# A change to a kernel

A Trainium2 kernel in Tile. Each change is traced through the code before it is run; then its result is given, and at the end why.

## The inputs

From the reference program:

~~~python
D_MODEL = 1024
BATCH = 1
SEQ = 512
DEPTH = 2
GRID_W = 64
CTX_LEN = 256
CONV_W = 512
CONV_K = 31
CONV_GROUPS = 8
RWKV_W = D_MODEL - CONV_W
HEAD = 64
N_HEADS = RWKV_W // HEAD
DECAY_RANK = 64
ICLR_RANK = 64
GATE_RANK = 160
SHIFT_K = 3
CONV_IN = 2 * CONV_W
RWKV_IN = 3 * RWKV_W + DECAY_RANK + ICLR_RANK + GATE_RANK
IN_COLS = CONV_IN + RWKV_IN
D_FF = -(-8 * D_MODEL // (3 * 256)) * 256
RMS_EPS = 1e-6
LN_EPS = 1e-5
GN_EPS = 64e-5
DECAY_SCALE = 0.606531
kernel_name = "hybrid_conformer_rwkv7_dit"
_drawn_inputs = setup_inputs
def setup_inputs(seed: int = 0) -> dict:
    key = jax.random.key(seed)
    ks = iter(jax.random.split(key, 40))
    def nrm(shape, scale):
        return jax.random.normal(next(ks), shape, jnp.float32) * scale
    L = DEPTH
    shift_base = jnp.array([0.25, 1.0, 0.25], jnp.float32)[None, :, None]
    return {
        "x": nrm((BATCH, SEQ, D_MODEL), 1.0),
        "c": nrm((BATCH, D_MODEL), 1.0),
        "ctx": nrm((BATCH, CTX_LEN, D_MODEL), 1.0),
        "c_ctx": nrm((D_MODEL,), 1.0),
        "ada_w": nrm((L, D_MODEL, 6 * D_MODEL), 0.5 * D_MODEL ** -0.5),
        "ada_b": nrm((L, 6 * D_MODEL), 0.02),
        "norm1_g": 1.0 + nrm((L, D_MODEL), 0.02),
        "norm2_g": 1.0 + nrm((L, D_MODEL), 0.02),
        "w_in": nrm((L, D_MODEL, IN_COLS), D_MODEL ** -0.5),
        "conv_w": nrm((L, CONV_K, CONV_W), CONV_K ** -0.5),
        "conv_b": nrm((L, CONV_W), 0.02),
        "cnorm_g": 1.0 + nrm((L, CONV_W), 0.02),
        "cnorm_b": nrm((L, CONV_W), 0.02),
        "shift_w": shift_base + nrm((L, SHIFT_K, RWKV_IN), 0.1),
        "decay_b0": jax.random.uniform(next(ks), (L, 2, RWKV_W), jnp.float32, -6.0, 0.0),
        "decay_up": nrm((L, 2, DECAY_RANK, RWKV_W), 0.5 * DECAY_RANK ** -0.5),
        "iclr_b0": nrm((L, 2, RWKV_W), 0.5),
        "iclr_up": nrm((L, 2, ICLR_RANK, RWKV_W), 0.5 * ICLR_RANK ** -0.5),
        "k_k": 0.85 + nrm((L, RWKV_W), 0.05),
        "k_a": 1.0 + nrm((L, RWKV_W), 0.05),
        "g_up": nrm((L, GATE_RANK, RWKV_W), GATE_RANK ** -0.5),
        "r_k": nrm((L, RWKV_W), 0.1),
        "gn_g": 1.0 + nrm((L, RWKV_W), 0.02),
        "gn_b": nrm((L, RWKV_W), 0.02),
        "w_out": nrm((L, D_MODEL, D_MODEL), D_MODEL ** -0.5),
        "ffn_wg": nrm((L, D_MODEL, D_FF), D_MODEL ** -0.5),
        "ffn_wu": nrm((L, D_MODEL, D_FF), D_MODEL ** -0.5),
        "ffn_wd": nrm((L, D_FF, D_MODEL), D_FF ** -0.5),
        "final_g": 1.0 + nrm((D_MODEL,), 0.02),
    }
def setup_inputs(seed=0):
    import zlib
    import numpy as np
    out = dict(_drawn_inputs(seed))
    spreads = {}
    factors = {'norm1_g': 5.126,
     'norm2_g': 18.586,
     'conv_b': 61.704,
     'cnorm_g': 200.0,
     'cnorm_b': 200.0,
     'decay_up': 6.745,
     'k_k': 83.153,
     'k_a': 14.927,
     'gn_g': 200.0,
     'gn_b': 200.0,
     'final_g': 7.297,
     'c_ctx': 4.996}
    for name, (base, spread) in spreads.items():
        noise = np.random.default_rng([zlib.crc32(name.encode()), seed]).standard_normal(out[name].shape)
        drawn = base * np.exp(spread * noise) if base else spread * noise
        out[name] = __import__('jax').numpy.asarray(drawn.astype(out[name].dtype))
    for name, factor in factors.items():
        out[name] = (out[name] * factor).astype(out[name].dtype)
    return out
~~~

## The kernel

This version passes the check below. Parts that the changes do not touch are left out, as marked.

~~~python
from contextlib import ExitStack
from itertools import chain as chain_
import numpy as np
import concourse.bass as bass
import concourse.tile as tile
from concourse import mybir
from concourse._compat import with_exitstack
F32 = mybir.dt.float32
F32R = mybir.dt.float32r
U8 = mybir.dt.uint8
AF = mybir.ActivationFunctionType
ALU = mybir.AluOpType
PSUM = bass.MemoryType.PSUM
D = 1024
SX, SC = 512, 256
T = SX + SC
DEPTH = 2
CONV_W, CONV_K = 512, 31
RW = 512
# ... lines 20 to 22 left out
C = 64
NCH = T // C
# ... lines 25 to 27 left out
PRM = {}
for _n, _w in (("ada_b", 48), ("n1", 8), ("n2", 8), ("conv_w", 4 * CONV_K), ("conv_b", 4), ("cn_g", 4),
               ("cn_b", 4), ("shift", 15 * 3), ("db", 8), ("ib", 8), ("k_k", 4), ("k_a", 4), ("r_k", 4),
               ("gn_g", 4), ("gn_b", 4)):
    PRM[_n] = (_o, _w)
    _o += _w
NPRM = _o
NCST = 128 * 4 + 2 + 256
O1 = 1024 + 3 * RW
WIN = [("wl", O1, 128)]
for _p in range(4):
    WIN += [(f"r{_p}", 1024 + 128 * _p, 128), (f"k{_p}", 1536 + 128 * _p, 128), (f"v{_p}", 2048 + 128 * _p, 128)]
# ... lines 40 to 45 stand in the diff
def _consts():
    ident = np.eye(128, dtype=np.float32)
    ones = np.full((128, 128), 1.0 / D, np.float32)
    blk = np.kron(np.eye(2), np.ones((64, 64))).astype(np.float32)
    cen = (np.eye(128) - blk / 64).astype(np.float32)
    sel = np.zeros((128, 2), np.float32)
    for j in range(4):
        sel[32 * j, 0] = sel[32 * j + 1, 1] = 1.0
    i, t = np.arange(64)[:, None], np.arange(64)[None, :]
    mb = np.concatenate([-1.0 * (i < t), 1.0 * (i <= t)], 1).astype(np.float32)
    mk = np.concatenate([i < t, i <= t], 1).astype(np.float32)
    gm = np.stack([np.concatenate([mk, mb], 0), np.concatenate([mb, mk], 0)], 1)
    gm = gm.reshape(128, 256)
    lm = []
    for s in LEVELS:
        low = ((i // (2 * s) == t // (2 * s)) & ((i // s) % 2 == 1) & ((t // s) % 2 == 0)).astype(np.float32)
        lm += [np.tile(low, (2, 1)), np.tile(low.T, (2, 1))]
    return np.ascontiguousarray(np.concatenate([ident, ones, blk, cen, sel, gm] + lm, 1))
def _cols(v):
    return v.reshape(-1, 128).T
def _pack(i):
    x = {}
    a = {k: np.asarray(v) for k, v in i.items()}
    x["xT"] = np.concatenate([a["x"][0], a["ctx"][0]], 0).T.reshape(8, 128, T)
    prm = np.zeros((128, DEPTH, NPRM), np.float32)
    for l in range(DEPTH):
# ... lines 72 to 77 left out
        put("n2", _cols(a["norm2_g"][l]))
        put("conv_w", a["conv_w"][l].reshape(CONV_K, 4, 128).transpose(2, 1, 0).reshape(128, -1))
# ... lines 80 to 83 left out
        for n in range(13):
            sh[:, n, :] = a["shift_w"][l][:, 128 * n:128 * n + 128].T
        for n in range(2):
            sh[:80, 13 + n, :] = a["shift_w"][l][:, 1664 + 80 * n:1744 + 80 * n].T
        put("shift", sh.reshape(128, 45))
        put("db", _cols(a["decay_b0"][l].reshape(-1)))
        put("ib", _cols(a["iclr_b0"][l].reshape(-1)))
        for n, s in (("k_k", "k_k"), ("k_a", "k_a"), ("r_k", "r_k"), ("gn_g", "gn_g"), ("gn_b", "gn_b")):
            put(n, _cols(a[s][l]))
    x["prm"] = prm.reshape(128, -1)
    x["cvec"] = np.stack([_cols(a["c"][0]), _cols(a["c_ctx"]), _cols(a["final_g"])], 2).reshape(128, 24)
    x["ada"] = a["ada_w"].reshape(DEPTH, 8, 128, 48, 128).transpose(0, 3, 2, 1, 4).reshape(DEPTH, 48, 128, 1024)
    w = a["w_in"].reshape(DEPTH, 8, 128, -1)
    x["win"] = np.concatenate(
        [w[..., c:c + n].transpose(0, 2, 1, 3).reshape(DEPTH, 128, 8 * n) for _, c, n in WIN], 2)
    lr = np.zeros((DEPTH, 4, 128, 2, 2, 128), np.float32)
    lr[:, :, 0:64, :, 0] = a["decay_up"].reshape(DEPTH, 2, 64, 4, 128).transpose(0, 3, 2, 1, 4)
# ... lines 101 to 107 stand in the diff
    f0, parts = 0, []
    for nf in FPARTS:
        parts.append(wd[:, f0:f0 + nf].transpose(0, 2, 3, 1, 4).reshape(DEPTH, 128, 8 * nf * 128))
        f0 += nf
    x["wd"] = np.concatenate(parts, 2)
# ... lines 113 to 126 stand in the diff
@with_exitstack
def net(ctx: ExitStack, tc: tile.TileContext, I, out):
    nc = tc.nc
    V, A, PE, G = nc.vector, nc.scalar, nc.tensor, nc.gpsimd
    cp = ctx.enter_context(tc.tile_pool(name="cp", bufs=1))
    lp = ctx.enter_context(tc.tile_pool(name="lp", bufs=1))
    hp = ctx.enter_context(tc.tile_pool(name="hp", bufs=16))
    wp = ctx.enter_context(tc.tile_pool(name="wp", bufs=WRAW))
    wh_p = ctx.enter_context(tc.tile_pool(name="wh", bufs=WRAW))
    pd = ctx.enter_context(tc.tile_pool(name="pd", bufs=3, space=PSUM))
    pw = ctx.enter_context(tc.tile_pool(name="pw", bufs=3, space=PSUM))
    pc_ = ctx.enter_context(tc.tile_pool(name="pc", bufs=2, space=PSUM))
    dr = ctx.enter_context(tc.tile_pool(name="dr", bufs=1, space=bass.MemoryType.DRAM))
    uid = [0]
    def nm(s):
        uid[0] += 1
        return f"{s}_{uid[0]}"
    tps = [None, None]
    def open_tmp(bufs):
        tps[0] = ExitStack()
        tps[1] = tps[0].enter_context(tc.tile_pool(name=nm("tp"), bufs=bufs))
    def tmp_(s="t"):
        return tps[1].tile([128, T], F32, tag="t", name=nm(s))
    xp = [None, None]
    def open_x(l):
        xp[0] = ExitStack()
        xp[1] = xp[0].enter_context(tc.tile_pool(name=f"x{l}", bufs=9))
    def close_x():
        xp[0].close()
    def xtile():
        return xp[1].tile([128, T], F32, tag="x", name=nm("x"))
    def bank(tag="w"):
        pool = {"d": pd, "w": pw, "c": pc_}[tag]
        return pool.tile([128, 512], F32, tag=tag, name=nm("p" + tag))
    def act(out, in_, func=AF.Copy, **k):
        A.activation(out=out, in_=in_, func=func, **k)
    def stt(out, in0, scalar, in1, op0, op1, **k):
        V.scalar_tensor_tensor(out=out, in0=in0, scalar=scalar, in1=in1, op0=op0, op1=op1, **k)
    def tt(out, a, b, op):
        V.tensor_tensor(out=out, in0=a, in1=b, op=op)
    def ts(out, a, s1, s2_, op0=ALU.mult, op1=ALU.add):
        V.tensor_scalar(out=out, in0=a, scalar1=s1, scalar2=s2_, op0=op0, op1=op1)
    def mm(out, lhsT, rhs, start=True, stop=True):
        PE.matmul(out=out, lhsT=lhsT, rhs=rhs, start=start, stop=stop)
    def soon():
        return tc.high_priority(60)
    def run(steps):
        for _ in steps:
# ... lines 175 to 193 stand in the diff
    one65 = cp.tile([128, 4, 65], F32, name="one65")
    V.memset(one65, 1.0)
    V.memset(one65[:, :, 0:1], 0.0)
    xs = []
# ... lines 198 to 204 stand in the diff
    cth = cp.tile([128, 8, 2], F32, name="cth")
    act(cth, cvec[:, :, 0:2], AF.Tanh, scale=0.5)
    stt(cth, cth, 1.0, cvec[:, :, 0:2], ADD, MUL)
    ts(cs[:, :, 0:2], cth, 0.5, 0.0)
    def ada_load(l, g, pool, bufs):
# ... lines 210 to 235 stand in the diff
        return [(0, SX)] + ([(SX, T)] if ncol == T else [])
    def banks(ncol, tag="d"):
        return [(bank(tag), a, b) for a, b in segs(ncol)]
    def dense(ps, w, m, acts):
        hi, lo = w
        nk = len(acts)
        for k, (ah, al) in enumerate(acts):
            for n, (wt, at) in enumerate(((hi, ah), (hi, al), (lo, ah))):
                for pt, a, b in ps:
                    mm(pt[:m, 0:b - a], wt[:, m * k:m * k + m], at.bitcast(F32R)[:, a:b],
                       k == 0 and n == 0, k == nk - 1 and n == 2)
            yield
    def hilo(src, ncol, pool=None):
        if pool is None:
            h, l = (hp.tile([128, T], F32, tag="h", name=nm("h")) for _ in range(2))
        else:
            h, l = (pool.tile([128, T], F32, tag="m", name=nm("mid")) for _ in range(2))
        act(h.bitcast(F32R)[:, :ncol], src[:, :ncol])
        tt(l.bitcast(F32R)[:, :ncol], src[:, :ncol], h[:, :ncol], SUB)
        return h, l
    def colsum(lhsT, src, ncol, tag="d"):
        ps = banks(ncol, tag)
        for pt, a, b in ps:
            mm(pt[:, 0:b - a], lhsT, src[:, a:b])
        return ps
    def rsqrt(dst, ps, bias):
        for pt, a, b in ps:
            act(dst[:, a:b], pt[:, 0:b - a], AF.Ln, bias=bias)
        n = ps[-1][2]
        act(dst[:, :n], dst[:, :n], AF.Exp, scale=-0.5)
    def rms(ncol):
        acc = tmp_("acc")
        act(acc[:, :ncol], xs[0][:, :ncol], AF.Square)
        for k in range(1, 8):
# ... lines 270 to 281 stand in the diff
            tt(t[:, :ncol], xs[k][:, :ncol], r[:, :ncol], MUL)
            for i, (c0, c1) in enumerate(segs(ncol)):
                act(t[:, c0:c1], t[:, c0:c1], AF.Identity, scale=s[:, k, i:i + 1], bias=b[:, k, i:i + 1])
            res.append(hilo(t, ncol))
        return res
    def shifted(ps, n, m, l, t):
        o = l * NPRM + PRM["shift"][0] + 3 * n
        w = [prm[:m, o + j:o + j + 1] for j in range(3)]
        for pt, a, b in ps:
            act(t[:m, a:b], pt[:m, 0:b - a], AF.Copy, scale=w[1])
            stt(t[:m, a + 1:b], pt[:m, 0:b - a - 1], w[0], t[:m, a + 1:b], MUL, ADD)
            stt(t[:m, a:b - 1], pt[:m, 1:b - a], w[2], t[:m, a:b - 1], MUL, ADD)
        return t
    def gn(src, ncol, e, g, b):
        pc = colsum(cen, src, ncol, "w")
        y = tmp_("gy")
        for pt, c0, c1 in pc:
            act(y[:, c0:c1], pt[:, 0:c1 - c0])
        sq = tmp_("gsq")
        act(sq[:, :ncol], y[:, :ncol], AF.Square, scale=0.125)
        yield
        pv = colsum(blk, sq, ncol, "w")
        rsqrt(sq, pv, e)
        tt(y[:, :ncol], y[:, :ncol], sq[:, :ncol], MUL)
        ts(y[:, :ncol], y[:, :ncol], g, b)
        return sq, y
# ... lines 308 to 327 stand in the diff
        def load():
            if len(raws) < len(todo):
                l, _, g = todo[len(raws)]
# ... lines 331 to 351 stand in the diff
        def pcol(n, j=0):
            o = l * NPRM + PRM[n][0] + j
            return prm[:, o:o + 1]
        der = lp.tile([128, 36], F32, tag="der", name=nm("der"))
        o = l * NPRM
        ts(der[:, 0:16], prm[:, o + PRM["db"][0]:o + PRM["db"][0] + 16], 0.5, 0.0)
        ts(der[:, 16:20], prm[:, o + PRM["k_a"][0]:o + PRM["k_a"][0] + 4], 0.5, 0.0)
        ts(der[:, 20:24], prm[:, o + PRM["k_a"][0]:o + PRM["k_a"][0] + 4], -0.5, 1.0)
# ... lines 360 to 370 stand in the diff
        xs = None
        close_x()
        tps[0].close()
        open_tmp(2)
        mctx = ExitStack()
        s2 = mctx.enter_context(tc.tile_pool(name=f"s2_{l}", bufs=2))
        s1 = mctx.enter_context(tc.tile_pool(name=f"s1_{l}", bufs=1))
# ... lines 378 to 395 stand in the diff
            ps = banks(ncol)
            col = n0
            for pt, a, b in ps:
                for k in range(8):
                    for n in range(npass(name)):
                        mm(pt[:m, 0:b - a], w[n // 2][:, m * k:m * k + m], h[k][n % 2].bitcast(F32R)[:, a:b],
                           k == 0 and n == 0, k == 7 and n == npass(name) - 1)
                        col += b - a
                        if col >= PCOL:
# ... lines 405 to 410 stand in the diff
                act(t[0:64, :ncol], t[0:64, :ncol], AF.Tanh)
                u["wl"] = t
            elif name[0] in "rkv":
                u[name] = shifted(ps, "rkv".index(name[0]) * 4 + p, m, l, mt(name[0], 2))
            elif name[0] == "g":
                t = shifted(ps, 13 + p, m, l, tmp_("g"))
                act(t[:m, :ncol], t[:m, :ncol], AF.Tanh, scale=0.5)
                ts(t[:m, :ncol], t[:m, :ncol], 0.5, 0.5)
                nc.sync.dma_start(out=gd[p, :, :ncol], in_=t[:m, :ncol])
            elif name[:2] == "cg":
                t = mt("z", 2)
                for pt, a, b in ps:
                    act(t[:, a:b], pt[:, 0:b - a], AF.Tanh, scale=0.5)
                u[name] = t
            else:
                z = u.pop(f"cg{p}")
                for pt, a, b in ps:
                    stt(z[:, a:b], z[:, a:b], 1.0, pt[:, 0:b - a], ADD, MUL)
                u[f"z{p}"] = z
        def conv(p):
            z = u.pop(f"z{p}")
            acc = mt("acc", 1)
            act(acc[:, :NE], z[:, :NE], AF.Identity,
                scale=cw[:, CONV_K * p + 15:CONV_K * p + 16], bias=pcol("conv_b", p))
            for j in range(CONV_K):
                if j == 15:
                    continue
                d = j - 15
                for a, b in segs(NE):
                    lo, hi = max(a, a - d), min(b, b - d)
                    stt(acc[:, lo:hi], z[:, lo + d:hi + d], cw[:, CONV_K * p + j:CONV_K * p + j + 1],
                        acc[:, lo:hi], MUL, ADD)
                if j == CONV_K - 1:
                    u[f"a{p}"] = acc
                yield
        def conv_out(p):
            acc = u.pop(f"a{p}")
# ... lines 448 to 454 stand in the diff
            k = u[f"k{p}"]
            lr = s1.tile([128, 2, 2, 128], F32, tag="lr", name=nm("lr"), bufs=LRB)
            nc.sync.dma_start(out=lr.rearrange("p d j c -> p (d j c)"), in_=I["lr"][l, p])
            kk = mt("kk", 1)
            act(kk[:, :T], k[:, :T], AF.Square, scale=pcol("k_k", p))
            yield
            ps = colsum(blk, kk, T, "w")
            for pt, a, b in ps:
                V.tensor_scalar(out=kk[:, a:b], in0=pt[:, 0:b - a], scalar1=1e-24, scalar2=None, op0=ALU.max)
            act(kk[:, :T], kk[:, :T], AF.Ln)
            act(kk[:, :T], kk[:, :T], AF.Exp, scale=-0.5)
            stt(kk[:, :T], k[:, :T], pcol("k_k", p), kk[:, :T], MUL, MUL)
            PS[p] = dict(k=k, kk=kk, lr=lr, y=None, seen=set(), S=None)
            yield
# ... lines 469 to 472 left out
        def dcols(ap, d, gi):
            if d == 0:
                c0 = C * nat(0, gi, 0)
                return ap[:, c0:c0 + 256].rearrange("p (c t) -> p c t", t=64)
            c0 = C * nat(1, gi, 3)
            return ap[:, c0:c0 + 256][:, ::-1].rearrange("p (c t) -> p c t", t=64)
        BS = {}
        def prep(b):
# ... lines 481 to 483 left out
            wl = u["wl"]
# ... lines 485 to 488 left out
            for d in range(2):
                pz = bank()
                lo = C * (nat(0, gi, 0) if d == 0 else nat(1, gi, 3))
# ... lines 492 to 521 left out
        def bonus(p):
# ... lines 523 to 526 left out
            ps = colsum(blk, bo, NE, "w")
# ... lines 528 to 551 left out
        def tokens(b, hf):
            p, gi = divmod(b, 3)
            P, B = PS[p], BS[b]
            bk = B["bk"]
            tT = s2.tile([128, 2, 4, 64], F32, tag="tT", name=nm("tT"), bufs=4)
            UV = s2.tile([128, 4, 2, 64], F32, tag="UV", name=nm("UV"), bufs=4)
            B["tT"].append(tT)
            B["UV"].append(UV)
            pt = [bank(), bank()]
            for s in range(2):
                for d in range(2):
                    cc = 2 * hf + s
                    o = 64 * (2 * s + d)
                    for hh in range(2):
                        hs = slice(64 * hh, 64 * hh + 64)
                        PE.transpose(pt[hh][:, o:o + 64],
                                     bk[hs, d, cc, hh:hh + 2, :].rearrange("p j t -> p (j t)"), ident[hs, hs])
            for hh in range(2):
                act(tT[:, hh, :, :], pt[hh][:, 0:256].rearrange("p (q j) -> p q j", j=64))
            yield
            pv = bank()
            for s in range(2):
                for d in range(2):
                    cc = 2 * hf + s
                    c0 = C * nat(0, gi, cc)
                    src = B["vr"][:, cc, :] if d else u[f"v{p}"][:, c0:c0 + 64]
                    o = 64 * (2 * s + d)
                    for hh in range(2):
                        hs = slice(64 * hh, 64 * hh + 64)
                        mm(pv[hs, o:o + 64], src[hs], ident[hs, hs])
            for hh in range(2):
                hs = slice(64 * hh, 64 * hh + 64)
                act(UV[hs, :, hh, :], pv[hs, 0:256].rearrange("p (q j) -> p q j", j=64))
            yield
# ... lines 586 to 619 left out
        def levels(b, hf):
            B = BS[b]
            Gt, Tm = B["G"][hf], B["T"][hf]
            for n, sz in enumerate(LEVELS):
                lm = lmask[:, n, :].rearrange("p (x t) -> p x t", x=2)
# ... lines 625 to 649 left out
        def chain(b, s):
# ... lines 651 to 695 left out
            yield
            if emit:
                if P["y"] is None:
                    P["y"] = mt("y", 1)
                py = bank("c")
                for d, hh in DH:
                    hs = slice(64 * hh, 64 * hh + 64)
                    q = 2 * s_ + d
                    if S is not None:
                        mm(py[hs, 64 * d:64 * d + 64], S[hs, d, :], KR[hs, d, s, 1, :], True, False)
                    mm(py[hs, 64 * d:64 * d + 64], UV[:, q, hh, :], Gt[:, hh, q, 64:128], S is None, True)
                for d in range(2):
                    n = nat(d, gi, s)
                    dst = P["y"][:, C * n:C * n + C]
                    if d:
                        dst = dst[:, ::-1]
                    if n in P["seen"]:
                        tt(dst, dst, py[:, 64 * d:64 * d + 64], ADD)
                    else:
                        act(dst, py[:, 64 * d:64 * d + 64])
                        P["seen"].add(n)
            yield
        def pair_out(p):
# ... lines 719 to 725 stand in the diff
        left = [0]
        def projection(names):
            w = win_load(names[0])
            for i, n in enumerate(names):
                nxt = None
                for _ in win(n, w, left[0]):
                    if nxt is None and i + 1 < len(names):
                        nxt = win_load(names[i + 1])
                    yield
                w = nxt
        def nsteps(names):
            return [-(-c // PCOL) for c in np.cumsum([8 * npass(n) * ncols(n) for n in names])]
        def weave(*lanes):
            order = sorted((first + (i + 1) * slots / n, j) for j, (first, slots, n, _) in enumerate(lanes) for i in range(n))
            for _, j in order:
                next(lanes[j][3], None)
        def z_part(b):
            yield from grams(b)
            base(b)
            yield
        def t_part(b, hf):
            inverses(b, hf)
            yield from levels(b, hf)
# ... lines 749 to 770 stand in the diff
                if gi == 0 and p:
                    lanes.append((0, 7, 2, pair_out(p - 1)))
                if co:
                    lanes.append((co[1], co[2], 3, conv_out(co[0])))
                for i, c0, cn, nt in cv:
                    if i not in taps:
                        taps[i] = conv(i)
                    lanes.append((c0, cn, nt, taps[i]))
                if b + 1 < 12:
                    lanes += [(0, 2, 2, tokens(b + 1, 1)), (12, 4, 4, t_part(b + 1, 0))]
                if gi == 0:
                    lanes.append((3, 12, 2, bonus(p)))
                if gi == 1 and p < 3:
# ... lines 784 to 837 stand in the diff
            for f in range(f0, f0 + nf):
                pp = []
                for j in range(2):
                    w = load_split(I["wgu"][l, f, j])
                    ps = banks(NE, "dw"[j])
                    run(dense(ps, w, 128, h))
                    pp.append(ps)
                t = tmp_("ft")
                for (pg, a, b), (pu, _, _) in zip(*pp):
                    act(t[:, a:b], pg[:, 0:b - a], AF.Tanh, scale=0.5)
                    stt(t[:, a:b], t[:, a:b], 1.0, pg[:, 0:b - a], ADD, MUL)
                    tt(t[:, a:b], t[:, a:b], pu[:, 0:b - a], MUL)
                mid.append(hilo(t, NE, mp))
            fend = f0 + nf == NF
            for n in range(8):
                w = load_split(I["wd"][l, :, woff:woff + 128 * nf], 128 * nf)
                woff += 128 * nf
                ps = banks(NE, "dw"[n % 2])
                run(dense(ps, w, 128, mid))
                xn = xs[n]
                if fend and not last:
                    xn = xtile()
                for i, (pt, a, b) in enumerate(ps):
# ... lines 861 to 889 left out
~~~

## The check

Each version is built for the chip and then run in the instruction-level simulator with its race detector on. The run must end, and the outputs must be finite and agree with the reference within bounds. A version can fail by a data race, a semaphore race, a deadlock, NaN or inf, wrong values, a read of memory that it has not written, or a refusal by the build. The simulator fills memory that was never written with NaN and refuses most reads of bytes that still belong to an earlier tile. Tile gives a tile its slot at its first write; tiles of one tag take their slots in the order in which the code first writes them, while other ready work may be reordered; a deadlock over slots is found when the kernel is built.

## Change 1, to the kernel above

~~~diff
--- before.py
+++ after.py
@@ -40,6 +40,7 @@
     if _p:
         WIN += [(f"cg{_p - 1}", 512 + 128 * (_p - 1), 128), (f"cv{_p - 1}", 128 * (_p - 1), 128)]
 WIN += [("cg3", 896, 128), ("cv3", 384, 128), ("g0", O1 + 128, 80), ("g1", O1 + 208, 80)]
+EARLY, LATE = [0, 1, 2, 4, 5, 6], [3, 7]
 LEVELS = (16, 32)
 BL = 16 * 64 + 16
 BW = 16 * 128 + 16
@@ -101,7 +102,9 @@
     lr[:, :, 64:128, :, 1] = a["iclr_up"].reshape(DEPTH, 2, 64, 4, 128).transpose(0, 3, 2, 1, 4)
     x["lr"] = lr.reshape(DEPTH, 4, 128, 512)
     x["gup"] = a["g_up"].reshape(DEPTH, 2, 80, RW).transpose(0, 2, 1, 3).reshape(DEPTH, 80, 1024)
-    x["wout"] = a["w_out"].reshape(DEPTH, 8, 128, 8, 128).transpose(0, 3, 2, 1, 4).reshape(DEPTH, 8, 128, 1024)
+    wo = a["w_out"].reshape(DEPTH, 8, 128, 8, 128).transpose(0, 3, 2, 1, 4)
+    x["wo1"] = wo[:, :, :, EARLY].reshape(DEPTH, 8, 128, 768)
+    x["wo2"] = wo[:, :, :, LATE].reshape(DEPTH, 2, 4, 128, 256).transpose(0, 1, 3, 2, 4).reshape(DEPTH, 2, 128, 1024)
     gu = np.stack([a["ffn_wg"], a["ffn_wu"]], 1).reshape(DEPTH, 2, 8, 128, NF, 128)
     x["wgu"] = gu.transpose(0, 4, 1, 3, 2, 5).reshape(DEPTH, NF, 2, 128, 1024)
     wd = a["ffn_wd"].reshape(DEPTH, NF, 128, 8, 128)
@@ -113,14 +116,17 @@
     x["cst"] = _consts()
     return {k: np.ascontiguousarray(v) for k, v in x.items()}
 NT = 3
-FILL0 = ("k0", "wl", "r0", "v0", "cg0", "cv0", "r1", "k1", "v1")
-FILL1 = ("cg1", "r2", "k2", "v2", "cv1", "r3", "k3", "v3", "cg2", "cv2", "cg3", "cv3", "g0", "g1")
-FILL = (((.09, .096), ((0, 0, 16, 15),), None, 4, 2), ((.09, .096), ((0, 0, 16, 15),), None, 4, 2),
-        ((.09, .096), (), (0, 2, 9), 4, 2), ((.09, .096), (), None, 4, 2),
-        ((.09, .096), ((1, 6, 10, 8),), None, 4, 2), ((.09, .096), ((1, 0, 16, 10),), None, 4, 2),
-        ((.09, .096), ((1, 0, 16, 12),), None, 4, 2), ((.09, .096), (), (1, 2, 9), 4, 2),
-        ((.07, .058), ((2, 0, 16, 15),), None, 4, 4), ((.07, .058), ((2, 0, 16, 15),), None, 4, 4),
-        ((.07, .058), ((3, 9, 7, 9),), (2, 0, 9), 4, 4), ((.07, .058), ((3, 0, 9, 21),), (3, 10, 6), 4, 4))
+FIRST = ("k0", "wl", "r0")
+FILL0 = (("v0", "r1", "k1", "v1", "cg0", "cv0"), ("v0", "r1", "k1", "v1", "cg0", "cv0", "cg1"))
+FILL1 = (("cg1", "r2", "k2", "v2", "cv1", "r3", "k3", "v3", "cg2", "cv2", "cg3", "cv3", "g0", "g1"),
+         ("r2", "k2", "v2", "cv1", "r3", "k3", "v3", "cg2", "cv2", "cg3", "cv3", "g0", "g1"))
+FILL = ((.1, ((0, 0, 16, 15),), None, 4, 2), (.1, ((0, 0, 16, 15),), None, 4, 2),
+        (.1, (), (0, 2, 9), 4, 2), (.1, (), None, 4, 2),
+        (.1, ((1, 0, 16, 10),), None, 4, 2), (.1, ((1, 0, 16, 10),), None, 4, 2),
+        (.1, ((1, 0, 16, 10),), None, 4, 2), (.1, ((2, 12, 4, 4),), (1, 2, 9), 4, 2),
+        (.1, ((2, 0, 16, 14),), None, 4, 4), (.1, ((2, 0, 10, 12),), (2, 11, 5), 4, 4),
+        (.0, ((3, 0, 16, 15),), None, 4, 4), (.0, ((3, 0, 8, 15),), (3, 9, 7), 4, 4))
+OUTQ = (.19, .4)
 WRAW = 2
 PCOL = 2048
 LRB = 1
@@ -175,19 +181,15 @@
             pass
     MUL, ADD, SUB = ALU.mult, ALU.add, ALU.subtract
     open_tmp(NT)
+    cvec = cp.tile([128, 8, 3], F32, name="cvec")
+    nc.sync.dma_start(out=cvec.rearrange("p a b -> p (a b)"), in_=I["cvec"])
     cst = cp.tile([128, NCST], F32, name="cst")
-    nc.sync.dma_start(out=cst, in_=I["cst"][:, 0:NCST])
+    nc.sync.dma_start(out=cst[:, 0:514], in_=I["cst"][:, 0:514])
+    prm = cp.tile([128, DEPTH * NPRM], F32, name="prm")
+    nc.sync.dma_start(out=prm, in_=I["prm"])
     ident, onesm, blk, cen = (cst[:, 128 * j:128 * j + 128] for j in range(4))
     sel = cst[:, 512:514]
     gmask = cst[:, 514:770].rearrange("p (h u j) -> p h u j", h=2, u=1)
-    lmask = cp.tile([128, 2, 128], U8, name="lmask")
-    lm = tmp_("lm")
-    nc.sync.dma_start(out=lm[:, 0:256], in_=I["cst"][:, NCST:NCST + 256])
-    V.tensor_copy(out=lmask.rearrange("p a b -> p (a b)"), in_=lm[:, 0:256])
-    prm = cp.tile([128, DEPTH * NPRM], F32, name="prm")
-    nc.sync.dma_start(out=prm, in_=I["prm"])
-    cvec = cp.tile([128, 8, 3], F32, name="cvec")
-    nc.sync.dma_start(out=cvec.rearrange("p a b -> p (a b)"), in_=I["cvec"])
     eps = cp.tile([128, 3], F32, name="eps")
     for j, e in enumerate((1e-6, 1e-5, 64e-5)):
         V.memset(eps[:, j:j + 1], e)
@@ -198,7 +200,7 @@
     open_x("in")
     for k in range(8):
         t = xtile()
-        nc.scalar.dma_start(out=t, in_=I["xT"][k])
+        nc.sync.dma_start(out=t, in_=I["xT"][k])
         xs.append(t)
     cs = cp.tile([128, 8, 32], F32, name="cs")
     V.memset(cs, 0.0)
@@ -210,26 +212,28 @@
         raw = pool.tile([128, 1024], F32, tag="a", name=nm("ada"), bufs=bufs)
         nc.sync.dma_start(out=raw, in_=I["ada"][l, g])
         return raw
-    def ada_group(l, g, mod, c0, pool, raw, nxt):
+    def ada_sums(raw, pool):
         ps = bank("d")
         for k in range(8):
             q = k % 4
             mm(ps[32 * q:32 * q + 32, 0:128], cs[:, k, :], raw[:, 128 * k:128 * k + 128], k < 4, k >= 4)
-        ev = pool.tile([128, 128], F32, tag="ev", name=nm("ev"), bufs=1)
+        ev = pool.tile([128, 128], F32, tag="ev", name=nm("ev"), bufs=2)
         act(ev, ps[:, 0:128])
-        nxt()
-        yield
+        return ev
+    def ada_cols(l, g, mod, sc, c0, ev):
         pt = bank("d")
         mm(pt[:, 0:2], ev, sel)
         o = l * NPRM + PRM["ada_b"][0] + g
         ts(mod[:, g - c0, :], pt[:, 0:2], prm[:, o:o + 1], 0.0, ADD, ADD)
-        yield
-    def load_split(ap, n=1024):
+        if sc is not None and g - c0 >= 8:
+            o = l * NPRM + PRM["n1" if c0 == 0 else "n2"][0] + g - c0 - 8
+            ts(sc[:, g - c0 - 8, :], mod[:, g - c0, :], 1.0, prm[:, o:o + 1], ADD, MUL)
+    def load_split(ap, n=1024, pool=None):
         raw = wp.tile([128, 1024], F32, tag="w", name=nm("raw"))
         nc.sync.dma_start(out=raw[:, :n], in_=ap)
-        hi = wh_p.tile([128, 1024], F32R, tag="wh", name=nm("wh"))
+        hi = (pool or wh_p).tile([128, 1024], F32R, tag="wh", name=nm("wh"))
         act(hi[:, :n], raw[:, :n])
-        lo = wh_p.tile([128, 1024], F32R, tag="wl", name=nm("wl"))
+        lo = (pool or wh_p).tile([128, 1024], F32R, tag="wl", name=nm("wl"))
         tt(lo[:, :n], raw[:, :n], hi[:, :n].bitcast(F32), SUB)
         return hi, lo
     def segs(ncol):
@@ -270,12 +274,11 @@
             sq = tmp_("sq")
             act(sq[:, :ncol], xs[k][:, :ncol], AF.Square)
             tt(acc[:, :ncol], acc[:, :ncol], sq[:, :ncol], ADD)
-        ps = colsum(onesm, acc, ncol)
+        ps = colsum(onesm, acc, ncol, "c")
         r = tmp_("rstd")
         rsqrt(r, ps, eps[:, 0:1])
         return r
-    def modulated(ncol, s, b):
-        r = rms(ncol)
+    def modulated(ncol, s, b, r):
         res = []
         for k in range(8):
             t = tmp_("nt")
@@ -308,20 +311,17 @@
     mods = {}
     def ada_start(l, part):
         n, c0 = (16 if part % 2 == 0 else 8), (0, 16, 24, 40)[part]
-        mods[l, part] = lp.tile([128, n, 2], F32, tag=f"mod{part}", name=nm("mod"), bufs=2), c0
-        return range(c0, c0 + n)
+        mod = lp.tile([128, n, 2], F32, tag=f"mod{part}", name=nm("mod"), bufs=2)
+        sc = None
+        if part % 2 == 0:
+            sc = lp.tile([128, 8, 2], F32, tag=f"sc{part}", name=nm("sc"), bufs=2)
+        mods[l, part] = mod, sc, c0
+        return [c0 + 8 * j + i for i in range(8) for j in range(n // 8)]
     def ada_end(l, part):
-        mod = mods[l, part][0]
-        if part % 2:
-            if part == 3:
-                ts(mod, mod, 0.5, 0.0)
-            mods[l, part] = mod
-            return
-        sc = lp.tile([128, 8, 2], F32, tag=f"sc{part}", name=nm("sc"), bufs=2)
-        o = l * NPRM + PRM["n1" if part == 0 else "n2"][0]
-        for i in range(2):
-            stt(sc[:, :, i], mod[:, 8:16, i], 1.0, prm[:, o:o + 8], ADD, MUL)
-        mods[l, part] = (mod, sc)
+        mod, sc, _ = mods[l, part]
+        if part == 3:
+            ts(mod, mod, 0.5, 0.0)
+        mods[l, part] = mod if part % 2 else (mod, sc)
     def ada_steps(parts, pool, bufs):
         todo = [(l, part, g) for l, part in parts for g in ada_start(l, part)]
         raws = []
@@ -331,21 +331,37 @@
                 raws.append(ada_load(l, g, pool, bufs))
         for _ in range(bufs):
             load()
+        last = None
         for i, (l, part, g) in enumerate(todo):
-            yield from ada_group(l, g, *mods[l, part], pool, raws[i], load)
+            ev = ada_sums(raws[i], pool)
+            load()
+            yield
+            if last:
+                ada_cols(*last)
+            last = l, g, *mods[l, part], ev
             if i + 1 == len(todo) or todo[i + 1][:2] != (l, part):
+                ada_cols(*last)
+                last = None
                 ada_end(l, part)
+            yield
     stash = dr.tile([8, 128, SX], F32, name="stash")
     gd = dr.tile([2, 80, T], F32, name="gd")
     md = dr.tile([8, 128, T], F32, name="md")
+    part = dr.tile([8, 128, T], F32, name="part")
+    lmask = cp.tile([128, 2, 128], U8, name="lmask")
     dimg = [dr.tile([16, 4 * BW], F32, name=f"dimg{j}") for j in range(3)]
-    zt = tmp_("zero")
-    V.memset(zt, 0.0)
-    for t in dimg:
-        fl_ = t.rearrange("q z -> (q z)").rearrange("(p z) -> p z", p=128)
-        for a in range(0, BW // 2, T):
-            b = min(BW // 2, a + T)
-            nc.sync.dma_start(out=fl_[:, a:b], in_=zt[:, 0:b - a])
+    def late_constants():
+        nc.sync.dma_start(out=cst[:, 514:NCST], in_=I["cst"][:, 514:NCST])
+        lm = tmp_("lm")
+        nc.sync.dma_start(out=lm[:, 0:256], in_=I["cst"][:, NCST:NCST + 256])
+        V.tensor_copy(out=lmask.rearrange("p a b -> p (a b)"), in_=lm[:, 0:256])
+        zt = tmp_("zero")
+        V.memset(zt, 0.0)
+        for t in dimg:
+            fl_ = t.rearrange("q z -> (q z)").rearrange("(p z) -> p z", p=128)
+            for a in range(0, BW // 2, T):
+                b = min(BW // 2, a + T)
+                nc.sync.dma_start(out=fl_[:, a:b], in_=zt[:, 0:b - a])
     for l in range(DEPTH):
         last = l == DEPTH - 1
         NE = SX if last else T
@@ -360,11 +376,35 @@
         ts(der[:, 24:32], prm[:, o + PRM["cn_g"][0]:o + PRM["cn_g"][0] + 8], 0.5, 0.0)
         cw = lp.tile([128, 4 * CONV_K], F32, tag="cw", name=nm("cw"))
         ts(cw, prm[:, o + PRM["conv_w"][0]:o + PRM["conv_w"][0] + 4 * CONV_K], 0.5, 0.0)
+        win_off = {}
+        off = 0
+        for name, c0, m in WIN:
+            win_off[name] = (off, m)
+            off += 8 * m
+        def ncols(name):
+            return T if name[0] in "wkv" else NE
+        first = ExitStack()
+        fp = first.enter_context(tc.tile_pool(name=f"first{l}", bufs=len(FIRST)))
+        def win_load(name, pool=None):
+            off, m = win_off[name]
+            return load_split(I["win"][l, :, off:off + 8 * m], 8 * m, pool)
+        r = rms(T)
+        wf = [win_load(n, fp) for n in FIRST]
         if l == 0:
-            with tc.tile_pool(name="ada0", bufs=6) as pool:
-                run(ada_steps([(0, 0)], pool, 6))
+            ada0 = first.enter_context(tc.tile_pool(name="ada0", bufs=6))
+            run(ada_steps([(0, 0)], ada0, 6))
         mod1, sc1 = mods[l, 0]
-        h = modulated(T, sc1, mod1[:, 0:8, :])
+        h = modulated(T, sc1, mod1[:, 0:8, :], r)
+        if l == 0:
+            late_constants()
+        pf = [banks(ncols(n), t) for n, t in zip(FIRST, "dwc")]
+        for k in range(8):
+            for n in range(3):
+                for w, ps in zip(wf, pf):
+                    for pt, a, b in ps:
+                        mm(pt[:, 0:b - a], w[n // 2][:, 128 * k:128 * k + 128], h[k][n % 2].bitcast(F32R)[:, a:b],
+                           k == 0 and n == 0, k == 7 and n == 2)
+        first.close()
         if l:
             for k in range(8):
                 nc.scalar.dma_start(out=stash[k], in_=xs[k][:, :SX])
@@ -378,18 +418,8 @@
         def mt(tag, bufs):
             return s1.tile([128, T], F32, tag=tag, name=nm(tag), bufs=bufs)
         u = {}
-        win_off = {}
-        off = 0
-        for name, c0, m in WIN:
-            win_off[name] = (off, m)
-            off += 8 * m
-        def win_load(name):
-            off, m = win_off[name]
-            return load_split(I["win"][l, :, off:off + 8 * m], 8 * m)
-        def ncols(name):
-            return T if name[0] in "wkv" else NE
         def npass(name):
-            return 3 if name in FILL0 else 4
+            return 3 if name in FILL0[l] else 4
         def win(name, w, n0):
             m = win_off[name][1]
             ncol = ncols(name)
@@ -405,6 +435,10 @@
                             col -= PCOL
                             yield
             left[0] = col
+            finish(name, ps)
+        def finish(name, ps):
+            m = win_off[name][1]
+            ncol = ncols(name)
             p = int(name[-1]) if name != "wl" else 0
             if name == "wl":
                 t = shifted(ps, 12, m, l, mt("wl", 1))
@@ -448,7 +482,10 @@
             t, y = yield from gn(acc, NE, eps[:, 1:2], der[:, 24 + p:25 + p], der[:, 28 + p:29 + p])
             act(t[:, :NE], y[:, :NE], AF.Tanh)
             stt(y[:, :NE], t[:, :NE], 1.0, y[:, :NE], ADD, MUL)
-            nc.sync.dma_start(out=md[p, :, :NE], in_=y[:, :NE])
+            if p < 3:
+                nc.sync.dma_start(out=md[p, :, :NE], in_=y[:, :NE])
+            else:
+                late.append(hilo(y, NE))
             yield
         PS = {}
         def pair_prep(p):
@@ -719,7 +756,71 @@
             P = PS.pop(p)
             _, yn = yield from gn(P["y"], NE, eps[:, 2:3], pcol("gn_g", p), pcol("gn_b", p))
             tt(yn[:, :NE], yn[:, :NE], P["bo"][:, :NE], ADD)
-            nc.sync.dma_start(out=md[4 + p, :, :NE], in_=yn[:, :NE])
+            if p < 3:
+                nc.sync.dma_start(out=md[4 + p, :, :NE], in_=yn[:, :NE])
+            else:
+                tt(yn[:, :NE], yn[:, :NE], gate3[0][:, :NE], MUL)
+                late.append(hilo(yn, NE))
+            yield
+        early, late, gate3 = [], [], []
+        def spare(i):
+            return mt("rk"[i % 2], 2)
+        def mix_early():
+            gs, gu = [], []
+            for j in range(2):
+                t = hp.tile([128, T], F32, tag="h", name=nm("gs"))
+                nc.sync.dma_start(out=t[:80, :NE], in_=gd[j, :, :NE])
+                gs.append(t)
+                t = hp.tile([128, T], F32, tag="h", name=nm("gu"))
+                nc.sync.dma_start(out=t[:80, 0:RW], in_=I["gup"][l, :, RW * j:RW * j + RW])
+                gu.append(t)
+            def load(i):
+                t = spare(i)
+                nc.sync.dma_start(out=t[:, :NE], in_=md[EARLY[i], :, :NE])
+                return t
+            def gate(p):
+                ps = banks(NE, "w")
+                for pt, a, b in ps:
+                    for j in range(2):
+                        mm(pt[:, 0:b - a], gu[j][:80, 128 * p:128 * p + 128], gs[j][:80, a:b], j == 0, j == 1)
+                return ps
+            ld = [load(i) for i in range(4)]
+            yield
+            for i in range(6):
+                t = ld[i]
+                if i >= 3:
+                    for pt, a, b in gate(i - 3):
+                        tt(t[:, a:b], pt[:, 0:b - a], t[:, a:b], MUL)
+                early.append(hilo(t, NE))
+                if i + 4 < 6:
+                    ld.append(load(i + 4))
+                yield
+            t = mt("v", 2)
+            for pt, a, b in gate(3):
+                act(t[:, a:b], pt[:, 0:b - a])
+            gate3.append(t)
+            yield
+        def out_early():
+            w = load_split(I["wo1"][l, 0], 768)
+            col = 0
+            for n in range(8):
+                res = spare(n)
+                nc.sync.dma_start(out=res[:, :NE], in_=I["xT"][n] if l == 0 else stash[n])
+                nxt = load_split(I["wo1"][l, n + 1], 768) if n < 7 else None
+                ps = banks(NE)
+                for pt, a, b in ps:
+                    for k in range(6):
+                        for j in range(3):
+                            mm(pt[:, 0:b - a], w[j // 2][:, 128 * k:128 * k + 128],
+                               early[k][j % 2].bitcast(F32R)[:, a:b], k == 0 and j == 0, k == 5 and j == 2)
+                            col += b - a
+                            if col >= PCOL:
+                                col -= PCOL
+                                yield
+                for i, (pt, a, b) in enumerate(ps):
+                    stt(res[:, a:b], pt[:, 0:b - a], mods[l, 1][:, n, i:i + 1], res[:, a:b], MUL, ADD)
+                nc.sync.dma_start(out=part[n, :, :NE], in_=res[:, :NE])
+                w = nxt
             yield
         ada = ada_steps([(l, 1), (l, 2), (l, 3)] + ([] if last else [(1, 0)]), s1, 1)
         taps = {}
@@ -749,22 +850,23 @@
         def chains(b):
             for s in range(4):
                 yield from chain(b, s)
-        proj = projection(FILL0 + FILL1)
+        proj = projection(FILL0[l] + FILL1[l])
         with tc.manual_schedule(engines={mybir.EngineType.PE}):
-            e = nsteps(FILL0)
-            e0 = dict(zip(FILL0, e))
+            for name, ps in zip(FIRST, pf):
+                finish(name, ps)
+            e = nsteps(FILL0[l])
             B8 = 24 * T / PCOL
-            at = lambda name, d, n, steps, w: (e0[name] + d * B8, w * B8, n, steps)
-            weave(at("k0", .1, 2, pair_prep(0), 1.0), at("r0", .1, 3, prep(0), 1.2),
-                  at("v0", .7, 3, z_part(0), .6), at("cg0", .6, 2, tokens(0, 0), .4), at("cg0", 1.1, 2, tokens(0, 1), .4),
-                  at("cv0", .6, 3, prep(1), 1.2), at("r1", 1.2, 3, z_part(1), .6), at("k1", .9, 2, tokens(1, 0), .3),
-                  at("k1", .5, 4, t_part(0, 0), .5), (0, e[-1], e[-1], proj))
-            total = 8 * sum(npass(n) * ncols(n) for n in FILL1) / PCOL
+            at = lambda d, w, n, steps: (e[0] + d * B8, w * B8, n, steps)
+            weave(at(-.9, .5, 2, pair_prep(0)), at(-.5, .9, 3, prep(0)), at(.9, .6, 3, z_part(0)),
+                  at(1.6, .4, 2, tokens(0, 0)), at(2.0, .4, 2, tokens(0, 1)), at(2.4, 1.0, 3, prep(1)),
+                  at(3.6, .6, 3, z_part(1)), at(3.9, .5, 4, t_part(0, 0)), at(4.3, .3, 2, tokens(1, 0)),
+                  (0, e[-1], e[-1], proj))
+            total = 8 * sum(npass(n) * ncols(n) for n in FILL1[l]) / PCOL
             share, done = 0.0, e[-1]
             for b in range(12):
                 p, gi = divmod(b, 3)
                 q, cv, co, *na = FILL[b]
-                share += q[l]
+                share += q
                 nproj = e[-1] + round(share * total) - done
                 done += nproj
                 lanes = [(0, 16, 16, chains(b)), (0, 4, 4, t_part(b, 1)), (0, 16, nproj, proj), (0, 16, 2 * na[l], ada)]
@@ -784,54 +886,38 @@
                     lanes.append((0, 2, 2, pair_prep(p + 1)))
                 if b + 2 < 12:
                     lanes += [(2, 4, 3, prep(b + 2)), (9, 4, 3, z_part(b + 2)), (13, 2, 2, tokens(b + 2, 0))]
+                if b == 9:
+                    oute, nout, odone = out_early(), 8 * 18 * NE // PCOL + 1, 0
+                if b == 10:
+                    lanes.append((0, 8, 8, mix_early()))
+                if b >= 10:
+                    n = round(OUTQ[b - 10] * nout)
+                    odone += n
+                    lanes.append((9, 7, n, oute) if b == 10 else (0, 16, n, oute))
                 weave(*lanes)
                 BS.pop(b)
-            run(pair_out(3))
-            run(proj)
             run(ada)
+            weave((0, 4, nout - odone, oute), (0, 4, 2, pair_out(3)))
         mctx.close()
         tps[0].close()
         open_tmp(NT)
         open_x(l)
-        mix = []
-        for k in range(4):
-            t = xtile()
-            nc.sync.dma_start(out=t[:, :NE], in_=md[k, :, :NE])
-            mix.append(t)
-        gs, gu = [], []
-        for j in range(2):
-            t = xtile()
-            nc.sync.dma_start(out=t[:80, :NE], in_=gd[j, :, :NE])
-            gs.append(t)
-            t = xtile()
-            nc.sync.dma_start(out=t[:80, 0:RW], in_=I["gup"][l, :, RW * j:RW * j + RW])
-            gu.append(t)
-        mh = [hilo(mix[k], NE) for k in range(4)]
-        for p in range(4):
-            t = xtile()
-            nc.sync.dma_start(out=t[:, :NE], in_=md[4 + p, :, :NE])
-            ps = banks(NE)
-            for pt, a, b in ps:
-                for j in range(2):
-                    mm(pt[:, 0:b - a], gu[j][:80, 128 * p:128 * p + 128], gs[j][:80, a:b], j == 0, j == 1)
-            for pt, a, b in ps:
-                tt(t[:, a:b], pt[:, 0:b - a], t[:, a:b], MUL)
-            mh.append(hilo(t, NE))
         xs = []
         for n in range(8):
             xn = xtile()
-            nc.scalar.dma_start(out=xn[:, :NE], in_=I["xT"][n] if l == 0 else stash[n])
+            nc.sync.dma_start(out=xn[:, :NE], in_=part[n, :, :NE])
             xs.append(xn)
         for n in range(8):
-            w = load_split(I["wout"][l, n])
+            if n % 4 == 0:
+                w = load_split(I["wo2"][l, n // 4])
             ps = banks(NE)
-            run(dense(ps, w, 128, mh))
+            run(dense(ps, [t[:, 256 * (n % 4):256 * (n % 4) + 256] for t in w], 128, late))
             for i, (pt, a, b) in enumerate(ps):
                 stt(xs[n][:, a:b], pt[:, 0:b - a], mods[l, 1][:, n, i:i + 1], xs[n][:, a:b], MUL, ADD)
         fctx = ExitStack()
         mp = fctx.enter_context(tc.tile_pool(name=f"mid_{l}", bufs=2 * max(FPARTS) + 4))
         mod2, sc2 = mods[l, 2]
-        h = modulated(NE, sc2, mod2[:, 0:8, :])
+        h = modulated(NE, sc2, mod2[:, 0:8, :], rms(NE))
         f0, woff = 0, 0
         for nf in FPARTS:
             mid = []
~~~

### Trace

1. The hunks in order.
- Constants: EARLY and LATE. Packing: `wout` becomes `wo1` and `wo2`. FILL0 and FILL1 become per layer, FIRST is new, FILL holds one share per block, and OUTQ is new.
- Setup: constant loads are reordered. `cst[:, 514:]`, `lmask` and the zeroing of `dimg` move to `late_constants`. `xT` is loaded from the sync queue.
- Ada: `ada_sums` and `ada_cols` are staggered, with tag `ev` bufs 2. `rms` takes its banks from tag `c`.
- Layer start: pool `first{l}`, weights `wf`, and banks `pf` of tags d, w, c. `finish` is split out of `win`.
- `conv_out` and `pair_out` keep part 3 in `late` (tag `h`). `mix_early` and `out_early` use tags h, r, k, v and DRAM `gd`, `md`, `part`.
- Block loop: new lanes, and `run(pair_out(3))` and `run(proj)` are gone. The tail reads `part` and `wo2`.

2. Packing. `wo[:, :, :, EARLY]` gives 6*128 = 768 columns. `wo2` reshapes to (2,4,128,256), then (2,128,4*256). The tail slices 256 columns per n%4 with k = 0, 1 for LATE [3, 7]. `late` is filled first by `conv_out(3)` in block 11, then by `pair_out(3)` after the loop. The order agrees.

3. Are the late constants read before they are loaded? `ada_cols` uses `sel` in columns 512:514, inside the first load `cst[:, 0:514]`. `rms` uses `onesm`, also inside. `gmask` and `lmask` serve the block code, and `late_constants()` is traced before that. This closes.

4. PSUM at the layer start. For l = 0 each of k0, wl, r0 takes two banks: d 2 of 3, w 2 of 3, c 2 of 2. The `rms` c banks are read by `rsqrt` before `pf`. The pools total 8 banks. All three groups are traced with starts at k == 0 and n == 0 and stops at k == 7 and n == 2, each alone in its bank. `finish` reads them before the weave. This closes.

5. Ada staggering. Each group yields twice. `ev` is read one group later, and bufs=2 holds the two live tiles. Part 1 has 8 groups; with 4 groups per block in layer 0, or 2 in layer 1, `mods[l, 1]` is a finished tile long before block 10, where `out_early` reads it. Layer 0 needs 48 groups and 12 blocks supply 48.

6. Tag `h`, 16 slots. `modulated` fills 16. `mix_early` writes 4 (`gs`, `gu`) plus 12 for `early`, which needs every projection matmul to be traced earlier. Then `late` takes 4 more, on the slots of `gs` and `gu`, whose last readers are in `gate(3)`, the eighth step in block 10. `conv_out(3)` runs in block 11. The order holds provided the projection matmuls are all out by block 9, which step 8 counts.

7. Spare tiles. `spare(i)` rotates r and k, and the third and fourth loads displace r3 and k3. `prep(11)` and `bonus(3)` belong to block 9. The body of `bonus` is partly left out, but its lane ends there. `mt("v", 2)` takes the slot of v2, not v3, which `tokens(11, 1)` reads. No fault is shown.

8. Does the projection generator finish without `run(proj)`? In `win`, each matmul adds `b - a`; at `col >= PCOL` (2048) it yields inside the loop. `left[0] = col` and `finish(name, ps)` come after the loop. Layer 0 has NE = 768. FILL0[0] has six names, each 8*3*768 = 18432 columns, or 9 yields, so `e[-1]` = 54. FILL1[0] has fourteen names, each 8*4*768 = 24576 columns, or 12 yields, so `total` = 168. The generator therefore yields 54 + 168 = 222 times.

9. How many times is it advanced? The first weave advances it 54 times. In the block loop `nproj = e[-1] + round(share * total) - done`. Block 0: share .1, round(16.8) = 17. Block 4: share .5, cumulative 84. Block 9: share is 1.0 to rounding, cumulative 168. Blocks 10 and 11 add .0, so `nproj` = 0 and the comprehension makes no entry. The total is 222 `next` calls.

10. Where does call 222 leave it? Each name's columns are an exact multiple of 2048, so `col` is 0 at the start of g1. Its first bank gives 32*512/2048 = 8 yields and its second 32*256/2048 = 4. The twelfth falls on the last matmul, k == 7 and n == 3. The generator is suspended there, before `finish("g1", ps)`. A 223rd call would run `finish`. The matmuls needed by step 6 are out, but the finish is not.

11. Does anything else advance `proj`? After block 11 come only `run(ada)`, the weave of `oute` with `pair_out(3)`, and `mctx.close()`. `run(proj)` was the drain and it is deleted. g0 is finished, since g1's first matmul follows it, so `gd[0]` is written.

12. What does `finish("g1")` write? Its branch for names beginning with g holds `nc.sync.dma_start(out=gd[p, :, :ncol], in_=t[:m, :ncol])`, the only writer of `gd`, with p = 1. `mix_early`, in block 10, does `nc.sync.dma_start(out=t[:80, :NE], in_=gd[j, :, :NE])` for j = 1. Even a call after block 10 would be too late. So `gd[1]` is read in layer 0 with no write at all, 80 by 768 floats, and no earlier layer wrote it.

13. Layer 1 for comparison. FILL0[1]: (3*768 + 4*512)*24/2048 = 51. FILL1[1]: (4*768 + 9*512)*32/2048 = 120. Both are exact, so the same suspension recurs, but layer 0 is met first.

14. Other conv timing. In layer 0 cv2 is the tenth name, at step 120 of 168. Block 7 slot 12 is at about 130, so z2 exists. In layer 1 cv2 ends at 88 against about 93. conv2 gets 4+14+12 = 30 taps. These close.

15. Space. `first` adds 3*(4+4) KiB. In the layer-0 start phase the printed pools are far below the roughly 208 KiB usable in the Trainium skill's SBUF page. The block phase grows by one `ev` of 512 bytes, and its total cannot be formed from the printed lines.

16. Weighing. The read of `gd[1]` is certain on every schedule, because its producer is never emitted. It reads unwritten memory, NaN in the simulator, for `gs[1]`. The NaN is the consequence of the unwritten read. Nothing found earlier stops the build. The forecast is a read of never-written memory in layer 0, block 10.

Verdict before the run: it reads memory that it has not written, or goes out of bounds (chance of passing: 4 in 100).

### Result

The version deadlocked.

~~~text
DeadlockException: Deadlock detected!
Tile der_1982_13379 (needed by I-13380, InstTensorScalarPtr from kernel.py::174) is waiting for a slot of tag 'der' of pool 'lp' (bufs=1); all of that tag's slots are held by der_10_130.
Tile cw_1983_13384 (needed by I-13385, InstTensorScalarPtr from kernel.py::174) is waiting for a slot of tag 'cw' of pool 'lp' (bufs=1); all of that tag's slots are held by cw_11_135.
Tile bo_1205_7494 (needed by I-7495, InstTensorScalarPtr from kernel.py::170) is waiting for a slot of tag 'bo' of pool 's1_0' (bufs=1); all of that tag's slots are held by bo_905_5588.
Tile k_1272_7877 (needed by I-7878, InstDMACopy from kernel.py::779) is waiting for a slot of tag 'k' of pool 's1_0' (bufs=2); all of that tag's slots are held by k_1270_7873, k_749_4633.
Tile acc_1273_7879 (needed by I-7880, InstActivation from kernel.py::168) is waiting for a slot of tag 'acc' of pool 's1_0' (bufs=1); all of that tag's slots are held by acc_1028_6338.
Tile ada_1194_7426 (needed by I-7427, InstDMACopy from kernel.py::213) is waiting for a slot of tag 'a' of pool 's1_0' (bufs=1); all of that tag's slots are held by ada_1162_7237.
Tile g_1188_7390 (needed by I-7391, InstActivation from kernel.py::168) is waiting for a slot of tag 't' of pool 'tp_130' (bufs=2); all of that tag's slots are held by gsq_1177_7312, gy_1176_7309.
Tile pd_1192_7415 (needed by I-7416, InstMatmult from kernel.py::176) is waiting for a slot of tag 'd' of pool 'pd' (bufs=3); all of that tag's slots are held by pd_1113_6899, pd_1114_6900, pd_1189_7400.
Tile wh_1329_8132 (needed by I-8133, InstActivation from kernel.py::168) is waiting for a slot of tag 'wh' of pool 'wh' (bufs=2); all of that tag's slots are held by wh_1116_6907, wh_1325_8124.
Tile raw_1377_8468 (needed by I-8469, InstDMACopy from kernel.py::233) is waiting for a slot of tag 'w' of pool 'wp' (bufs=2); all of that tag's slots are held by raw_1328_8130, raw_1348_8257.
[cut]
~~~

## Trying a fix

The `t` line is the root. In layer 0, block 9, `pair_out(2)` opens `gy_1176` and `gsq_1177` at slot 3.5 and resumes at 7. Call 157 of `proj`, sixth of that block's 17, traces `g_1188` in `finish("g0")` at 5.65. It waits for their slots, so g0's banks `pd_1113` and `pd_1114` stay unread; g1 holds `pd_1189`. The ada sum at slot 6 needs `pd_1192` and stops PE, kept in program order, before the `colsum(blk, sq, ...)` that would free `t`. The new shares set this. One repair is a gate tile outside `t`: tag `r` serves both gates and layers, because r2's slot is free. The other waits printed follow; the list is cut. The patch also mends steps 10 to 12: `run(proj)` before `mix_early` writes `gd[1]`.

~~~diff
--- before.py
+++ after.py
@@ -448,5 +448,5 @@
                 u[name] = shifted(ps, "rkv".index(name[0]) * 4 + p, m, l, mt(name[0], 2))
             elif name[0] == "g":
-                t = shifted(ps, 13 + p, m, l, tmp_("g"))
+                t = shifted(ps, 13 + p, m, l, mt("r", 2))
                 act(t[:m, :ncol], t[:m, :ncol], AF.Tanh, scale=0.5)
                 ts(t[:m, :ncol], t[:m, :ncol], 0.5, 0.5)
@@ -890,4 +890,5 @@
                     oute, nout, odone = out_early(), 8 * 18 * NE // PCOL + 1, 0
                 if b == 10:
+                    run(proj)
                     lanes.append((0, 8, 8, mix_early()))
                 if b >= 10:
~~~

The gate tile takes a slot last read in block 6, so g0's banks are freed before the ada sum needs one. The tag keeps two slots and adds no space. `run(proj)` makes the one missing call in each layer before block 10 reads `gd`. The `out_early` counts, 55 and 37, agree with its yields. What remains is a slot or space conflict in left-out bodies such as `bonus`, which overlaps `conv_out(2)` in block 9. Chance of passing: 77 in 100.

The patched version passed the check.

The pass confirms the two edits together and neither alone; the patched version was not run on a chip. The "call 157" above counts from the end of the first weave's 54 calls; it is call 211 of `proj` in all. The first cures the cycle, the second supplies a write that no schedule gave. Given up is little: the gates share `r` with the spare tiles, and g1's finish is fixed before block 10's weave. That r2's slot is free, "last read in block 6", rests partly on left-out bodies. Moving `pair_out(2)`'s lane or the shares was another place to mend.

## Why change 1 failed

The deciding rule comes from the code and the message: a tile keeps its slot until its last use, and `tc.manual_schedule` fixes the PE order. A third tile of a two-slot tag, written between the two halves of `gn`, therefore waits for a matmul that may stand behind one needing its own banks.

In layer 0 of the kernel before the change, g0's finish fell at slot 1.3 of block 11, before `conv_out(3)` at 12, 14 and 16, and g1's followed `run(pair_out(3))`.

The second fault has its own rule: a generator that yields only inside its loop needs one call more than it has yields before the code after the loop runs. The deleted `run(proj)` had made that call.

On a chip. The build stops while the instructions are being ordered, so no program exists and nothing reaches a chip.

The trace in hindsight. No step visited tag `t`. Steps 4 and 6 count PSUM at the layer start and tag `h`, and step 14 checks conv timing only, while step 16 states "Nothing found earlier stops the build". The move of g0's finish in layer 0 from block 11 into block 9 was never weighed, so step 16's forecast and the verdict are wrong: the build stops before any read can run. Step 9's own cumulative counts, set beside `lanes.append((0, 7, 2, pair_out(p - 1)))` and `open_tmp(2)`, place `tmp_("g")` between the two halves of `gn` before any run.

Steps 8 to 12 did find a real second fault. How the check would report it was not run, since the build stops first.

To carry over. When a fill schedule moves a projection's finish to another block, place its temporary tile between the numbered steps of every lane that uses the same tag. Then check whether the holder's release needs an instruction that comes later in a fixed engine order than one waiting for a slot that the moved code would free, here a matmul waiting for that projection's banks.
